# A change to a kernel

A Trainium2 kernel in raw Bass. Each change is traced through the code before it is run; then its result is given, and at the end why.

## The inputs

From the reference program:

~~~python
D_MODEL = 2048
BATCH = 1
SEQ = 256
DEPTH = 1
CHUNK = 64
Q_BLOCK = 128
MIX_WIDTH = D_MODEL
EPS = 1e-6
MLA_HEADS = 8
MLA_Q_LORA = 512
MLA_KV_LORA = 256
MLA_NOPE = 128
MLA_ROPE = 64
MLA_V = 128
ROPE_BASE = 10000.0
SB_HEADS = 8
SB_DIM = 64
FOX_HEADS = 8
FOX_DIM = 64
IN_SIZES = (MLA_Q_LORA, MLA_KV_LORA, MLA_ROPE, 3 * SB_HEADS * SB_DIM, 3 * FOX_HEADS * FOX_DIM, FOX_HEADS)
IN_WIDTH = MLA_Q_LORA + MLA_KV_LORA + MLA_ROPE + 3 * SB_HEADS * SB_DIM + 3 * FOX_HEADS * FOX_DIM + FOX_HEADS
OUT_SIZES = (MLA_HEADS * MLA_V, SB_HEADS * SB_DIM, FOX_HEADS * FOX_DIM)
D_FF = 4 * D_MODEL
kernel_name = 'hybrid_mla_stickbreak_fox_block'
_drawn_inputs = setup_inputs
def setup_inputs(seed: int = 0) -> dict:
    key = jax.random.key(seed)
    ks = jax.random.split(key, 20)
    n = jax.random.normal
    f32 = jnp.float32
    L, D = DEPTH, D_MODEL
    return {
        'x': n(ks[0], (BATCH, SEQ, D), f32),
        'c': n(ks[1], (BATCH, D), f32),
        'w_ada': n(ks[2], (L, D, 6 * D), f32) * (0.5 * D ** -0.5),
        'b_ada': n(ks[3], (L, 6 * D), f32) * 0.01,
        'norm_mix': 1.0 + 0.02 * n(ks[4], (L, D), f32),
        'w_in': n(ks[5], (L, D, IN_WIDTH), f32) * D ** -0.5,
        'q_norm': 1.0 + 0.02 * n(ks[6], (L, MLA_Q_LORA), f32),
        'w_uq': n(ks[7], (L, MLA_Q_LORA, MLA_HEADS * (MLA_NOPE + MLA_ROPE)), f32) * MLA_Q_LORA ** -0.5,
        'kv_norm': 1.0 + 0.02 * n(ks[8], (L, MLA_KV_LORA), f32),
        'w_ukv': n(ks[9], (L, MLA_KV_LORA, MLA_HEADS * (MLA_NOPE + MLA_V)), f32) * MLA_KV_LORA ** -0.5,
        'b_forget': 0.1 * n(ks[10], (L, FOX_HEADS), f32),
        'out_norm': 1.0 + 0.02 * n(ks[11], (L, MIX_WIDTH), f32),
        'w_out': n(ks[12], (L, MIX_WIDTH, D), f32) * MIX_WIDTH ** -0.5,
        'norm_ffn': 1.0 + 0.02 * n(ks[13], (L, D), f32),
        'w_ff1': n(ks[14], (L, D, D_FF), f32) * D ** -0.5,
        'w_ff2': n(ks[15], (L, D_FF, D), f32) * D_FF ** -0.5,
        'final_norm': 1.0 + 0.02 * n(ks[16], (D,), f32),
    }
def setup_inputs(seed=0):
    import zlib
    import numpy as np
    out = dict(_drawn_inputs(seed))
    spreads = {}
    factors = {'b_ada': 2.997,
     'norm_mix': 8.0,
     'q_norm': 8.0,
     'kv_norm': 8.0,
     'b_forget': 8.0,
     'out_norm': 21.845,
     'norm_ffn': 16.76,
     'final_norm': 24.563}
    for name, (base, spread) in spreads.items():
        noise = np.random.default_rng([zlib.crc32(name.encode()), seed]).standard_normal(out[name].shape)
        drawn = base * np.exp(spread * noise) if base else spread * noise
        out[name] = __import__('jax').numpy.asarray(drawn.astype(out[name].dtype))
    for name, factor in factors.items():
        out[name] = (out[name] * factor).astype(out[name].dtype)
    return out
~~~

## The kernel

This version passes the check below. Parts that the changes do not touch are left out, as marked.

~~~python
from contextlib import ExitStack
import numpy as np
import concourse.bass as bass
from concourse import mybir
P = 128
D, S, FF = 2048, 256, 8192
EPS = 1e-6
KT = D // P
H, QL, KVL, NOPE, ROPE, VD = 8, 512, 256, 128, 64, 128
DH = 64
CHUNK, ROPE_BASE = 64, 10000.0
MASKED = -1e30
BW = 512
UK = 2
UC = UK * BW
RING = 4
LAG = RING
AHEAD = LAG + RING
U_IN = 8 * (KT // UK)
U_UQ, U_UKV = 3 * (QL // P // UK), 4 * (KVL // P // UK)
U_LAT = U_UQ + U_UKV
LAT_ENDS = [1, 3, 5, 6, 7, 8, 9]
U_OUT = (D // BW) * (KT // UK)
HALF = FF // 2 // P
U_FF1 = (FF // 2 // BW) * (KT // UK)
U_FF2 = (D // BW) * (HALF // UK)
B_LAT = U_IN
B_OUT = B_LAT + U_LAT
B_FF = B_OUT + U_OUT
UNITS = B_FF + 2 * (U_FF1 + U_FF2)
AC = 1024
CPS = KT * (D // AC)
ADA = 4
SH_A, SC_A, G_A, SH_M, SC_M, G_M = range(6)
QT = KT // 4
QC = KT
A_GA, A_SHM, A_SCM, A_GM = (4 * QC + n * CPS for n in range(4))
Z_Q, Z_GA, Z_SHM, Z_SCM, Z_GM = (lambda q: q + 1), 5, 6, 7, 8
def use_in(q, blk):
    return 9 * q + 1 + blk
USE_LSTAT = 36
USE_LAT = 37
USE_ROT, USE_VM, USE_VS, USE_GA = 44, 45, 46, 47
USE_OT = 48
USE_SHM = 50
USE_OUT = 51
USE_FSTAT, USE_FMOD = 55, 56
USE_FF1A, USE_GM, USE_FF2A = 57, 65, 66
USE_FF1B, USE_FF2B, USE_END = 70, 78, 82
READY = {use: n + 1 for n, use in enumerate((
    0, 9, 18, 27, USE_LSTAT, USE_ROT, USE_VM, USE_VS, USE_GA, USE_OT, USE_OT + 1, USE_SHM,
    USE_FSTAT, USE_FMOD, USE_GM, USE_END))}
E_LAT, E_OUT, E_FF1A, E_FF2A, E_FF1B, E_FF2B = 32, 39, 43, 51, 55, 63
R_MIX, R_CQ, R_CKV, R_O, R_FFN = 0, 8, 10, 11, 19
C_C, C_B, C_MIX, C_FFN, C_OUT, C_FIN, C_QN, C_KVN, C_BF, C_ONE = np.cumsum(
    [0, KT, 6 * KT, KT, KT, KT, KT, QL // P, KVL // P, 1]).tolist()
C_END = C_ONE + P
K_ID, K_ROT, K_COS, K_SIN, K_FOX, K_SB, K_MLA, K_SEG, K_SEL = np.cumsum(
    [0, P, P, S, S, 3 * P, 3 * P, 3 * P, 3 * P]).tolist()
K_END = K_SEL + H
F32, F32R = mybir.dt.float32, mybir.dt.float32r
ALU, ACT, AX = mybir.AluOpType, mybir.ActivationFunctionType, mybir.AxisListType
SB, ML, FX, HEADS = 0, 1, 2, 3 * H
def kind(i):
    return i % 3
def place(i):
    return (0, 2, 1)[kind(i)] * H + i // 3
def width(i):
    return VD if kind(i) == ML else DH
def softmaxes(i):
    return i - (i + 2) // 3
T_CQ, T_CKV, T_KR, T_F, T_SB, T_FX = 0, 4, 6, 7, 8, 20
def hybrid_block(nc, xt_in, cols_in, consts_in, w_ada, weights, out):
    ctx = ExitStack()
    with ctx:
        def sb(name, shape, dt=F32, at=ctx):
            return at.enter_context(nc.sbuf_tensor(name, shape, dt))
        def sem(name):
            return ctx.enter_context(nc.semaphore(name))
        raw = sb("raw", [P, RING, UK, BW])
        w_hi = sb("w_hi", [P, RING, UK, BW], F32R)
        w_lo = sb("w_lo", [P, RING, UK, BW], F32R)
        xT = sb("xT", [P, KT, S])
        ada = sb("ada", [P, ADA, AC])
        accA = sb("accA", [P, D])
        tmp = sb("tmp", [P, 4, S])
        tmp2 = sb("tmp2", [P, 4, S])
        cols = sb("cols", [P, C_END])
        mod = sb("mod", [P, 6, KT])
        c_act = sb("c_act", [P, KT])
        gain = sb("gain", [P, KT])
        rstd = sb("rstd", [P, 2, S])
        small = sb("small", [P, 4 * KT])
        with ExitStack() as r:
            q_nope = sb("q_nope", [P, H, S], F32, r)
            k_nope = sb("k_nope", [P, H, S], F32, r)
            q_rope = sb("q_rope", [P, H // 2, S], F32, r)
            rope_raw = sb("rope_raw", [P, H // 2, S], F32, r)
            with ExitStack() as v:
                vT = sb("vT", [P, H, S], F32, v)
            o_tok0 = sb("o_tok0", [P, D], F32, r)
        hT = sb("hT", [P, KT, 2, S], F32R)
        with ExitStack() as r:
            foxA = sb("foxA", [P, S], F32, r)
            foxG = sb("foxG", [P, S], F32, r)
            foxB = sb("foxB", [P, 2, S], F32, r)
            pT = sb("pT", [P, 32, S], F32, r)
            consts = sb("consts", [P, K_END], F32, r)
            v_mla = sb("v_mla", [P, 2, H * VD], F32, r)
            o_tok1 = sb("o_tok1", [P, D], F32, r)
            with ExitStack() as v:
                lat = sb("lat", [P, 6, 2, S], F32R, v)
            zm = sb("zm", [P, 3, 3 * P], F32, r)
            el = sb("el", [P, 2, 3 * P], F32, r)
            stick = sb("stick", [P, 2, 3 * P], F32, r)
        act = sb("act", [P, HALF, 2, S], F32R)
        ssq = sb("ssq", [P, 4, S])
        sq = sb("sq", [P, 4, S])
        v_sb = pT[:, T_CQ:T_CQ + 4, :].rearrange("p a b -> p (a b)").rearrange("p (t n) -> p t n", t=2)
        v_fx = pT[:, T_SB + 8:T_SB + 12, :].rearrange("p a b -> p (a b)").rearrange("p (t n) -> p t n", t=2)
        o_tok = [o_tok0, o_tok1]
        ones = cols[:, C_ONE:C_ONE + P]
        ident = consts[:, K_ID:K_ID + P]
        def scratch(t):
            return t[:, :, :].rearrange("p a b -> p (a b)")
        probs = [scratch(tmp)[:, i * 384:i * 384 + 384] for i in range(2)]
        probsT = [scratch(tmp2)[:, i * 384:i * 384 + 384] for i in range(2)]
        osq = [scratch(t)[:, 768:1024] for t in (tmp, tmp2)]
        neg_max = small[:, 0:2]
        row = sb("row", [P, HEADS, 2])
        rinv = sb("rinv", [P, HEADS, 2])
        hss = sb("hss", [P, HEADS, 2])
        mx = sb("mx", [P, HEADS, 2])
        ps = [ctx.enter_context(nc.psum_tensor(f"ps{i}", [P, 4, 512], F32)) for i in range(2)]
        ld_cols, ld_x, ld_const, ld_out = sem("ld_cols"), sem("ld_x"), sem("ld_const"), sem("ld_out")
        raw_full = [sem(f"raw_full{i}") for i in range(RING)]
        ada_full = [sem(f"ada_full{i}") for i in range(ADA)]
        hi_done = sem("hi_done")
        lo_vec, lo_pool = sem("lo_vec"), sem("lo_pool")
        unit_used = sem("unit_used")
        psum_ready = sem("psum_ready")
        psum_free = sem("psum_free")
        tmp_ready = sem("tmp_ready")
        acc_done = sem("acc_done")
        silu_s, mod_s, gain_s = sem("silu_s"), sem("mod_s"), sem("gain_s")
        sum_s = sem("sum_s")
        gated = sem("gated")
        zeroed = sem("zeroed")
        part_added = sem("part_added")
        x_new = sem("x_new")
        sq_done, ssq_done = sem("sq_done"), sem("ssq_done")
        ms_s, rt_s, rstd_s = sem("ms_s"), sem("rt_s"), sem("rstd_s")
        t_ready, op_hi, op_lo = sem("t_ready"), sem("op_hi"), sem("op_lo")
        relu2, act_hi, act_lo = sem("relu2"), sem("act_hi"), sem("act_lo")
        lsq = sem("lsq")
        rope_s, rope_c = sem("rope_s"), sem("rope_c")
        va_s = sem("va_s")
        f_s, fa_s, fg_s, fb_s, fm_s = sem("f_s"), sem("fa_s"), sem("fg_s"), sem("fb_s"), sem("fm_s")
        a_sc, a_zm, a_mx, a_ab, a_ex, a_ln = (sem(n) for n in ("a_sc", "a_zm", "a_mx", "a_ab", "a_ex", "a_ln"))
        a_sp, a_scan, a_w, a_p, a_tr, a_pt, a_pv = (
            sem(n) for n in ("a_sp", "a_scan", "a_w", "a_p", "a_tr", "a_pt", "a_pv"))
        a_ri, a_o, a_sq, a_ss, a_n = (sem(n) for n in ("a_ri", "a_o", "a_sq", "a_ss", "a_n"))
        q_sc, fin_s = sem("q_sc"), sem("fin_s")
        block = ctx.enter_context(nc.Block())
        def lo_count(u0, step, it, j):
            return (u0 + j) // 2 + 1 + (step // 2) * it
        def lo_sem(u):
            return lo_vec if u % 2 == 0 else lo_pool
        def head_col(i):
            return VD * (i // 3) if kind(i) == ML else H * VD + DH * place(i)
        @block.sync
        def _(sp):
            def load_unit(u0, step, it, j, fresh=False):
                if not fresh:
                    sp.wait_ge(lo_sem(u0 + j), lo_count(u0 - RING, step, it, j))
                slot = (u0 + j) % RING
                sp.dma_start(raw[:, slot, :, :].rearrange("p k n -> p (k n)"),
                             weights[u0 + j + step * it, :, :]).then_inc(raw_full[slot], 16)
            def load_ada(a0, zeros, step, it, j, fresh=False):
                if not fresh:
                    sp.wait_ge(acc_done, a0 + j - ADA + 1 + zeros + step * it)
                slot = (a0 + j) % ADA
                sp.dma_start(ada[:, slot, :], w_ada[a0 + j + step * it, :, :]).then_inc(ada_full[slot], 16)
# ... lines 184 to 213 left out
            for j in range(ADA):
                load_ada(A_SHM, Z_GA, 0, 0, j)
            with sp.Fori(0, CPS // ADA) as it:
                for j in range(ADA):
                    load_ada(A_SHM + ADA, Z_SHM, ADA, it, j)
            with sp.Fori(0, U_OUT // RING) as it:
                for j in range(RING):
                    load_unit(B_OUT + AHEAD, RING, it, j)
                    load_ada(A_SCM + ADA, Z_SCM, RING, it, j)
            with sp.Fori(0, CPS // 4 - 1) as it:
                for j in range(8):
                    load_unit(B_FF + AHEAD, 8, it, j)
                    if j % 2 == 1:
                        load_ada(A_GM + ADA, Z_GM, ADA, it, j // 2)
            rest = B_FF + AHEAD + 2 * (CPS - ADA)
            with sp.Fori(0, (UNITS - rest) // RING) as it:
                for j in range(RING):
# ... lines 231 to 237 left out
        def _(sc):
            def hi(u0, step, it, j):
                slot = (u0 + j) % RING
                sc.wait_ge(raw_full[slot], 16 * ((u0 + j) // RING + 1) + (16 * step // RING) * it)
                if u0 + j >= RING:
                    sc.wait_ge(unit_used, u0 + j - RING + 1 + step * it)
                sc.activation(w_hi[:, slot, :, :], raw[:, slot, :, :], ACT.Copy).then_inc(hi_done, 1)
            def copy_low(use, used, step, it):
                sc.wait_ge(unit_used, used + step * it)
                sc.wait_ge(psum_free, use + 1 + 2 * it)
                sc.activation(tmp[:, :, :], ps[use % 2][:, :, S:2 * S], ACT.Copy).then_inc(tmp_ready, 1)
            def square(x_count, n, blk, n_blk, n_sq):
                sc.wait_ge(x_new, x_count + n)
                if n_sq:
                    sc.wait_ge(ssq_done, n_blk)
                sc.activation(sq[:, :, :], xT[:, bass.ds(blk, 4), :], ACT.Square).then_inc(sq_done, 1)
            def root(n, halves=1):
                sc.wait_ge(ms_s, n)
                sc.activation(rstd[:, 0:halves, :], rstd[:, 0:halves, :], ACT.Sqrt).then_inc(rt_s, 1)
            def operand_hi(n, dst, bias):
                sc.wait_ge(t_ready, n + 1)
                t = tmp[:, 2 * (n % 2):2 * (n % 2) + 2, :]
                if bias is None:
                    sc.activation(dst[:, :, 0, :], t, ACT.Copy).then_inc(op_hi, 1)
                else:
                    sc.activation(dst[:, 0, 0, :], t[:, 0, :], ACT.Identity, bias=bias[:, 0:1])
                    sc.activation(dst[:, 1, 0, :], t[:, 1, :], ACT.Identity, bias=bias[:, 1:2]).then_inc(op_hi, 1)
            sc.wait_ge(ld_cols, 16)
            sc.activation(c_act[:, :], cols[:, C_C:C_C + KT], ACT.Exp, scale=-1.0).then_inc(silu_s, 1)
            sc.wait_ge(ld_x, 16)
            for b in range(4):
# ... lines 269 to 290 left out
            for n in range(3):
                operand_hi(R_CQ + n, lat[:, 2 * n:2 * n + 2, :, :], None)
            fx = foxB[0:H, 0, :]
            fl = foxB[0:H, 1, :]
            sc.wait_ge(f_s, 1)
            sc.activation(fl, fx, ACT.Abs).then_inc(f_s, 1)
            sc.wait_ge(f_s, 2)
            sc.activation(fl, fl, ACT.Exp, scale=-1.0).then_inc(f_s, 1)
            sc.wait_ge(f_s, 3)
            sc.activation(fl, fl, ACT.Ln, bias=cols[0:H, C_ONE:C_ONE + 1]).then_inc(f_s, 1)
            sc.wait_ge(f_s, 6)
            sc.activation(foxG[32:32 + H, :], foxA[0:H, :], ACT.Copy, scale=-1.0).then_inc(fg_s, 1)
            for n, e in enumerate(LAT_ENDS):
                for u in range(LAG if n == 0 else LAT_ENDS[n - 1] + 1 + LAG, e + 1 + LAG):
                    hi(B_LAT, 0, 0, u)
                copy_low(USE_LAT + n, B_LAT + e + 1, 0, 0)
            sc.wait_ge(psum_ready, READY[USE_VM])
            sc.activation(v_mla[:, 0, :], ps[USE_VM % 2][:, 0:2, :].rearrange("p a b -> p (a b)"),
                          ACT.Copy).then_inc(va_s, 1)
            sc.wait_ge(psum_ready, READY[USE_VS])
            sc.activation(v_sb, ps[USE_VS % 2][:, 0:2, :], ACT.Copy).then_inc(va_s, 1)
            def soft_parts(i):
                n = i // 3
                e = el[:, n % 2, :]
                sc.wait_ge(a_zm, i + 1)
                if n >= 2:
                    sc.wait_ge(a_scan, n - 1)
                sc.activation(e, zm[:, i % 3, :], ACT.Abs).then_inc(a_ab, 1)
                sc.wait_ge(a_ab, n + 1)
                sc.activation(e, e, ACT.Exp, scale=-1.0).then_inc(a_ex, 1)
                sc.wait_ge(a_ex, n + 1)
                sc.activation(e, e, ACT.Ln, bias=cols[:, C_ONE:C_ONE + 1]).then_inc(a_ln, 1)
            def weights_of(i):
                p = probs[i % 2]
                if i >= 2:
                    sc.wait_ge(a_tr, i - 1)
                if kind(i) == SB:
                    sc.wait_ge(a_w, i // 3 + 1)
                    sc.activation(p, zm[:, i % 3, :], ACT.Exp).then_inc(a_p, 1)
                else:
                    sc.wait_ge(a_mx, 2 * softmaxes(i) + 2)
                    sc.activation(p[:, 0:P], zm[:, i % 3, 0:P], ACT.Exp, bias=mx[:, place(i), 0:1],
                                  accum_out=row[:, place(i), 0:1])
                    sc.activation(p[:, P:3 * P], zm[:, i % 3, P:3 * P], ACT.Exp, bias=mx[:, place(i), 1:2],
                                  accum_out=row[:, place(i), 1:2]).then_inc(a_p, 1)
            def copy_pt(i):
                sc.wait_ge(a_tr, i + 1)
                if i >= 2:
                    sc.wait_ge(a_pv, i - 1)
                sc.activation(probsT[i % 2], ps[0][:, 2 + i % 2, 0:3 * P], ACT.Copy).then_inc(a_pt, 1)
            for t in range(HEADS + 3):
                if t < HEADS and kind(t) == SB:
                    soft_parts(t)
                if 0 <= t - 2 < HEADS:
                    weights_of(t - 2)
                if 0 <= t - 3 < HEADS:
                    copy_pt(t - 3)
            sc.wait_ge(ms_s, 3)
            sc.activation(hss[:, :, :], hss[:, :, :], ACT.Sqrt).then_inc(rt_s, 1)
            for j in range(8):
                operand_hi(R_O + j, hT[:, 2 * j:2 * j + 2, :, :], None)
            with sc.Fori(0, 2) as it:
                for b in range(2):
                    for j in range(8):
                        hi(B_OUT + LAG, 16, it, 8 * b + j)
                    copy_low(USE_OUT + b, B_OUT + 8 * b + 8, 16, it)
                    square(b + 1, 2 * it, 4 * b + 8 * it, 4 + b + 2 * it, True)
            root(4)
            for j in range(8):
                if j == 0:
                    sc.wait_ge(mod_s, 10)
                operand_hi(R_FFN + j, hT[:, 2 * j:2 * j + 2, :, :], mod[:, SH_M, 2 * j:2 * j + 2])
            for half in range(2):
                base = B_FF + half * (U_FF1 + U_FF2)
                use1 = (USE_FF1A, USE_FF1B)[half]
                with sc.Fori(0, 4) as it:
                    for b in range(2):
                        for j in range(8):
                            hi(base + LAG, 16, it, 8 * b + j)
                        copy_low(use1 + b, base + 8 * b + 8, 16, it)
                        sc.wait_ge(relu2, 8 * half + b + 1 + 2 * it)
                        sc.activation(act[:, bass.ds(4 * b + 8 * it, 4), 0, :], tmp2[:, :, :],
                                      ACT.Copy).then_inc(act_hi, 1)
                use2 = (USE_FF2A, USE_FF2B)[half]
                def down(it, last=False):
                    for b in range(2):
                        for j in range(16):
                            if not (last and b == 1 and j >= 16 - LAG):
                                hi(base + U_FF1 + LAG, 32, it, 16 * b + j)
                        copy_low(use2 + b, base + U_FF1 + 16 * b + 16, 32, it)
                        if half == 1:
                            square(8 + b + 1, 2 * it, 4 * b + 8 * it, 8 + b + 2 * it, True)
# ... lines 383 to 390 left out
        def _(gp):
            def lo(u0, step, it, j):
                if (u0 + j) % 2 == 1:
                    slot = (u0 + j) % RING
                    gp.wait_ge(hi_done, u0 + j + 1 + step * it)
                    gp.tensor_tensor(w_lo[:, slot, :, :], raw[:, slot, :, :],
                                     w_hi[:, slot, :, :].bitcast(F32), ALU.subtract).then_inc(lo_pool, 1)
            def gate(n, n_it, blk, g, g_it):
                gp.wait_ge(sum_s, n + n_it)
                gp.tensor_tensor(tmp2[:, :, :], tmp2[:, :, :],
                                 mod[:, g, bass.ds(g_it, 4)].unsqueeze(2).to_broadcast([P, 4, S]),
                                 ALU.mult).then_inc(gated, 1)
                gp.wait_ge(gated, n + n_it)
                x = xT[:, bass.ds(blk, 4), :]
                gp.tensor_tensor(x, x, tmp2[:, :, :], ALU.add).then_inc(x_new, 1)
            def add_squares(n):
                gp.wait_ge(sq_done, n)
                gp.tensor_tensor(ssq[:, :, :], ssq[:, :, :], sq[:, :, :], ALU.add).then_inc(ssq_done, 1)
            gp.memset(ssq[:, :, :], 0.0).then_inc(zeroed, 1)
            gp.memset(pT[:, :, :], 0.0).then_inc(part_added, 1)
            gp.wait_ge(zeroed, 1)
            for b in range(4):
                add_squares(b + 1)
            for j in range(RING):
                lo(0, 0, 0, j)
            for q in range(4):
                with gp.Fori(0, 4) as it:
                    for b in range(2):
                        for j in range(2):
                            lo(QC * q + LAG, 4, it, 2 * b + j)
                        gp.wait_ge(psum_free, use_in(q, b) + 2 + 2 * it)
                        gp.wait_ge(part_added, 8 * q + b + 1 + 2 * it)
                        part = pT[:, bass.ds(4 * b + 8 * it, 4), :]
                        gp.tensor_tensor(part, part, tmp2[:, :, :], ALU.add).then_inc(part_added, 1)
            gp.memset(foxA[:, :], 0.0).then_inc(fm_s, 1)
            gp.memset(foxG[:, :], 0.0).then_inc(fm_s, 1)
            gp.wait_ge(fm_s, 2)
            gp.memset(foxA[32:32 + H, :], 1.0).then_inc(fm_s, 1)
            gp.wait_ge(fm_s, 3)
            gp.memset(foxG[0:H, :], 1.0).then_inc(fm_s, 1)
            gp.wait_ge(fm_s, 4)
            for j in range(LAG, U_LAT + LAG):
                lo(B_LAT, 0, 0, j)
            def stick_weight(i):
                gp.wait_ge(a_scan, i // 3 + 1)
                z = zm[:, i % 3, :]
                gp.tensor_tensor(z, z, stick[:, i // 3 % 2, :], ALU.subtract).then_inc(a_w, 1)
            def fox_operand(i):
                n = i // 3
                if n >= 2:
                    gp.wait_ge(a_sc, i - 5)
                gp.tensor_scalar(foxB[:, n % 2, :], foxG[:, :], consts[:, K_SEL + n:K_SEL + n + 1], None,
                                 ALU.mult).then_inc(fb_s, 1)
            def out_square(i):
                d = width(i)
                gp.wait_ge(a_o, i + 1)
                if i >= 2:
                    gp.wait_ge(a_ss, i - 1)
                for q in range(2):
                    o = o_tok[q][:, head_col(i):head_col(i) + d]
                    ins = gp.tensor_tensor(osq[i % 2][:, q * d:q * d + d], o, o, ALU.mult)
                ins.then_inc(a_sq, 1)
            for t in range(HEADS + 5):
                if t == 0:
                    gp.wait_ge(fg_s, 1)
                if t + 2 < HEADS and kind(t + 2) == FX:
                    fox_operand(t + 2)
                if 0 <= t - 1 < HEADS and kind(t - 1) == SB:
                    stick_weight(t - 1)
                if 0 <= t - 4 < HEADS:
                    out_square(t - 4)
            gp.wait_ge(a_n, 4)
            gp.memset(ssq[:, :, :], 0.0).then_inc(zeroed, 1)
            gp.wait_ge(zeroed, 2)
            with gp.Fori(0, 2) as it:
                for b in range(2):
                    for j in range(8):
                        lo(B_OUT + LAG, 16, it, 8 * b + j)
                    gate(b + 1, 2 * it, 4 * b + 8 * it, G_A, 4 * b + 8 * it)
                    add_squares(6 + b + 1 + 2 * it)
            gp.wait_ge(psum_ready, READY[USE_FSTAT])
            gp.memset(ssq[:, :, :], 0.0).then_inc(zeroed, 1)
            gp.wait_ge(zeroed, 3)
            for half in range(2):
                base = B_FF + half * (U_FF1 + U_FF2)
                with gp.Fori(0, 4) as it:
                    for j in range(16):
                        lo(base + LAG, 16, it, j)
                def down(it, last=False):
                    for b in range(2):
                        for j in range(16):
                            if not (last and b == 1 and j >= 16 - LAG):
                                lo(base + U_FF1 + LAG, 32, it, 16 * b + j)
                        gate(4 + 4 * half + b + 1, 2 * it, 4 * b + 8 * it, G_M, 4 * b + 8 * it)
                        if half == 1:
                            add_squares(10 + b + 1 + 2 * it)
                if half == 0:
                    with gp.Fori(0, 2) as it:
# ... lines 489 to 493 left out
        def _(ve):
            def lo(u0, step, it, j):
                if (u0 + j) % 2 == 0:
                    slot = (u0 + j) % RING
                    ve.wait_ge(hi_done, u0 + j + 1 + step * it)
                    ve.tensor_tensor(w_lo[:, slot, :, :], raw[:, slot, :, :],
                                     w_hi[:, slot, :, :].bitcast(F32), ALU.subtract).then_inc(lo_vec, 1)
            def add_chunk(a0, kt0, zeros, step, it, j):
                slot = (a0 + j) % ADA
                early = a0 < A_GA
                half = (a0 // QC) % 2 if early else (a0 + j) % 2
                kt = kt0 + j + step * it if early else kt0 + j // 2 + (step // 2) * it
                ve.wait_ge(ada_full[slot], 16 * ((a0 + j) // ADA + 1) + (16 * step // ADA) * it)
                ve.wait_ge(acc_done, a0 + j - (0 if early else 1) + zeros + step * it)
                dst = accA[:, half * AC:(half + 1) * AC]
                ve.scalar_tensor_tensor(out=dst, in0=ada[:, slot, :], scalar=c_act[:, bass.ds(kt, 1)],
                                        in1=dst, op0=ALU.mult, op1=ALU.add).then_inc(acc_done, 1)
            def clear_acc(halves, chunks, zeros):
                lo_h, hi_h = halves
                ve.memset(accA[:, lo_h * AC:hi_h * AC], 0.0).then_inc(acc_done, 1)
                ve.wait_ge(acc_done, chunks + zeros)
            def mean(use, bank, half, width):
                return ve.tensor_scalar(rstd[:, half, :], ps[use % 2][:, bank, 0:S], 1.0 / width, EPS,
                                        ALU.mult, ALU.add)
            def invert(n, done, halves=1):
                ve.wait_ge(rt_s, n)
                ve.reciprocal(rstd[:, 0:halves, :], rstd[:, 0:halves, :]).then_inc(rstd_s, 1)
                ve.wait_ge(rstd_s, done)
            def read_mod(use, bank, g, k0=0, n=KT, at=0):
                src = C_B + KT * g + k0
                return ve.tensor_tensor(mod[:, g, k0:k0 + n], ps[use % 2][:, bank, at:at + n],
                                        cols[:, src:src + n], ALU.add)
            def make_gain(g, c, k0=0, n=KT):
                ve.scalar_tensor_tensor(out=gain[:, k0:k0 + n], in0=mod[:, g, k0:k0 + n], scalar=1.0,
                                        in1=cols[:, c + k0:c + k0 + n], op0=ALU.add,
                                        op1=ALU.mult).then_inc(gain_s, 1)
            def slot_of(n):
                return tmp[:, 2 * (n % 2):2 * (n % 2) + 2, :]
            def scaled_pair(n, src, g, half):
                if n >= 2:
                    ve.wait_ge(op_lo, n - 1)
                for k in range(2):
                    ins = ve.scalar_tensor_tensor(out=slot_of(n)[:, k, :], in0=src[:, k, :], scalar=g[:, k:k + 1],
                                                  in1=rstd[:, half, :], op0=ALU.mult, op1=ALU.mult)
                ins.then_inc(t_ready, 1)
            def operand_lo(n, dst, bias):
                ve.wait_ge(op_hi, n + 1)
                if bias is None:
                    ve.tensor_tensor(dst[:, :, 1, :], slot_of(n), dst[:, :, 0, :].bitcast(F32),
                                     ALU.subtract).then_inc(op_lo, 1)
                else:
                    for k in range(2):
                        ins = ve.scalar_tensor_tensor(out=dst[:, k, 1, :], in0=slot_of(n)[:, k, :],
                                                      scalar=bias[:, k:k + 1], in1=dst[:, k, 0, :].bitcast(F32),
                                                      op0=ALU.add, op1=ALU.subtract)
                    ins.then_inc(op_lo, 1)
            def modulated_norm(r0, shift, j0, j1):
                for j in range(j0, j1 + 1):
                    if j < j1:
                        scaled_pair(r0 + j, xT[:, 2 * j:2 * j + 2, :], gain[:, 2 * j:2 * j + 2], 0)
                    if j > j0:
                        i = j - 1
                        operand_lo(r0 + i, hT[:, 2 * i:2 * i + 2, :, :], mod[:, shift, 2 * i:2 * i + 2])
            def sum_halves(dst, use, n_use, e, n_e, it, done):
                ve.wait_ge(tmp_ready, e + 1 + n_e * it)
                ve.tensor_tensor(dst, ps[use % 2][:, :, 0:S], tmp[:, :, :], ALU.add).then_inc(done, 1)
# ... lines 560 to 620 left out
            ve.wait_ge(f_s, 4)
            ve.scalar_tensor_tensor(out=fx, in0=fx, scalar=0.0, in1=fl, op0=ALU.min,
                                    op1=ALU.subtract).then_inc(f_s, 1)
            ve.wait_ge(f_s, 5)
# ... lines 625 to 628 left out
            for n, e in enumerate(LAT_ENDS):
# ... lines 630 to 633 left out
                sum_halves(dests[n], USE_LAT + n, 0, E_LAT + n, 0, 0, psum_free)
            for j in range(28, CPS):
                add_chunk(A_GA, 0, Z_GA, 0, 0, j)
            cos, sin = consts[:, K_COS:K_COS + S], consts[:, K_SIN:K_SIN + S]
            cos4 = cos.unsqueeze(1).to_broadcast([P, 4, S])
            sin4 = sin.unsqueeze(1).to_broadcast([P, 4, S])
            rot = ps[USE_ROT % 2]
            ve.tensor_tensor(q_rope[:, :, :], rope_raw[:, :, :], cos4, ALU.mult).then_inc(rope_s, 1)
            ve.tensor_tensor(rstd[:, 0, :], pT[:, T_KR, :], cos, ALU.mult).then_inc(rope_s, 1)
            ve.wait_ge(psum_ready, READY[USE_ROT])
            ve.tensor_tensor(tmp2[:, :, :], rot[:, 0:2, :].rearrange("p b (h t) -> p (b h) t", h=2), sin4,
                             ALU.mult).then_inc(rope_s, 1)
            ve.tensor_tensor(rstd[:, 1, :], rot[:, 2, 0:S], sin, ALU.mult).then_inc(rope_s, 1)
            ve.wait_ge(rope_s, 4)
            ve.sem_inc(psum_free, 1)
            ve.tensor_tensor(q_rope[:, :, :], q_rope[:, :, :], tmp2[:, :, :], ALU.add).then_inc(rope_c, 1)
            ve.tensor_tensor(pT[:, T_KR, :], rstd[:, 0, :], rstd[:, 1, :], ALU.add).then_inc(rope_c, 1)
            ve.wait_ge(va_s, 1)
            ve.tensor_copy(v_mla[:, 1, :], ps[USE_VM % 2][:, 2:4, :].rearrange("p a b -> p (a b)"))\
                .then_inc(psum_free, 1)
            ve.wait_ge(va_s, 2)
            ve.tensor_copy(v_fx, ps[USE_VS % 2][:, 2:4, :]).then_inc(psum_free, 1)
            ve.wait_ge(psum_ready, READY[USE_GA])
            read_mod(USE_GA, 0, G_A).then_inc(mod_s, 1)
            ve.wait_ge(mod_s, 9)
            ve.sem_inc(psum_free, 1)
            clear_acc((0, 2), A_SHM, Z_SHM)
            def masked_scores(i):
                s = ps[0][:, i % 2, 0:3 * P]
                z = zm[:, i % 3, :]
                ve.wait_ge(a_sc, i + 1)
                if i >= 3:
                    ve.wait_ge(a_p, i - 2)
                if kind(i) == ML:
                    ve.scalar_tensor_tensor(out=z, in0=s, scalar=(NOPE + ROPE) ** -0.5,
                                            in1=consts[:, K_MLA:K_MLA + 3 * P], op0=ALU.mult,
                                            op1=ALU.add).then_inc(a_zm, 1)
                else:
                    k = K_SB if kind(i) == SB else K_FOX
                    ve.tensor_tensor(z, s, consts[:, k:k + 3 * P], ALU.add).then_inc(a_zm, 1)
                if kind(i) != SB:
                    ve.wait_ge(a_zm, i + 1)
                    ve.tensor_reduce(mx[:, place(i), 0:1], z[:, 0:P], AX.X, ALU.max, negate=True).then_inc(a_mx, 1)
                    ve.tensor_reduce(mx[:, place(i), 1:2], z[:, P:3 * P], AX.X, ALU.max, negate=True).then_inc(a_mx, 1)
            def stick_sums(i):
                n = i // 3
                e, z, r = el[:, n % 2, :], zm[:, i % 3, :], stick[:, n % 2, :]
                ve.wait_ge(a_ln, n + 1)
                ve.scalar_tensor_tensor(out=e, in0=z, scalar=0.0, in1=e, op0=ALU.max,
                                        op1=ALU.add).then_inc(a_sp, 1)
                ve.wait_ge(a_sp, n + 1)
                if n >= 2:
                    ve.wait_ge(a_w, n - 1)
                ve.tensor_tensor_scan(r[:, ::-1], consts[:, K_SEG:K_SEG + 3 * P][:, ::-1], e[:, ::-1], 0.0,
                                      ALU.mult, ALU.add).then_inc(a_scan, 1)
            def read_output(i):
                d, c, at = width(i), head_col(i), place(i)
                ve.wait_ge(a_pv, i + 1)
                if kind(i) != SB:
                    ve.reciprocal(rinv[:, at, :], row[:, at, :]).then_inc(a_ri, 1)
                    ve.wait_ge(a_ri, softmaxes(i) + 1)
                for q in range(2):
                    o, src = o_tok[q][:, c:c + d], ps[1][:, i % 2, q * d:(q + 1) * d]
                    if kind(i) != SB:
                        ins = ve.tensor_scalar(o, src, rinv[:, at, q:q + 1], None, ALU.mult)
                    else:
                        ins = ve.tensor_copy(o, src)
                ins.then_inc(a_o, 1)
            def sum_squares(i):
                d = width(i)
                ve.wait_ge(a_sq, i + 1)
                ve.tensor_reduce(hss[:, place(i), :], osq[i % 2][:, 0:2 * d].rearrange("p (q d) -> p q d", q=2),
                                 AX.X, ALU.add).then_inc(a_ss, 1)
            for t in range(HEADS + 5):
                if t < HEADS:
                    masked_scores(t)
                if 0 <= t - 1 < HEADS and kind(t - 1) == SB:
                    stick_sums(t - 1)
                if 0 <= t - 4 < HEADS:
                    read_output(t - 4)
                if 0 <= t - 5 < HEADS:
                    sum_squares(t - 5)
                for j in range(min(CPS, CPS * t // 26), min(CPS, CPS * (t + 1) // 26)):
                    add_chunk(A_SHM, 0, Z_SHM, 0, 0, j)
            ve.wait_ge(a_ss, HEADS)
            narrow = hss[:, 0:2 * H, :]
            ve.tensor_scalar(narrow, narrow, 1.0 / DH, EPS, ALU.mult, ALU.add)
            ve.tensor_scalar(hss[:, 2 * H:HEADS, :], hss[:, 2 * H:HEADS, :], 1.0 / VD, EPS, ALU.mult,
                             ALU.add).then_inc(ms_s, 1)
            ve.wait_ge(rt_s, 3)
            ve.reciprocal(hss[:, :, :], hss[:, :, :]).then_inc(a_ri, 1)
            ve.wait_ge(a_ri, 2 * H + 1)
            for first, n, d, c in ((2 * H, H, VD, 0), (0, 2 * H, DH, H * VD)):
                for q in range(2):
                    o = o_tok[q][:, c:c + n * d].rearrange("p (h d) -> p h d", d=d)
                    ve.tensor_tensor(o, o, hss[:, first:first + n, q].unsqueeze(2).to_broadcast([P, n, d]),
                                     ALU.mult).then_inc(a_n, 1)
            for j in range(9):
                if j < 8:
                    use = USE_OT + j // 4
                    ve.wait_ge(psum_ready, READY[use])
                    ve.wait_ge(op_lo, R_O + j - 1)
                    ins = ve.tensor_tensor(slot_of(R_O + j),
                                           ps[use % 2][:, j % 4, :].rearrange("p (k t) -> p k t", k=2),
                                           cols[:, C_OUT + 2 * j:C_OUT + 2 * j + 2].unsqueeze(2).to_broadcast([P, 2, S]),
                                           ALU.mult)
                    ins.then_inc(t_ready, 1)
                    if j % 4 == 3:
                        ve.wait_ge(t_ready, R_O + j + 1)
                        ve.sem_inc(psum_free, 1)
# ... lines 744 to 769 left out
            for half in range(2):
# ... lines 771 to 774 left out
                with ve.Fori(0, 4) as it:
                    for b in range(2):
                        for j in range(8 * b, 8 * b + 8):
                            lo(base + LAG, 16, it, j)
                            if half == 0 and j % 2 == 1:
                                add_chunk(A_GM, 0, Z_GM, 8, it, 4 * b + j % 8 // 2)
                        sum_halves(tmp2[:, :, :], use1 + b, 2, e1 + b, 2, it, psum_free)
# ... lines 782 to 794 left out
                def down(it, last=False):
                    for b in range(2):
                        for j in range(16):
                            if not (last and b == 1 and j >= 16 - LAG):
                                lo(base + U_FF1 + LAG, 32, it, 16 * b + j)
                        if half == 0:
                            ve.wait_ge(x_new, 4 + b + 2 * it)
                        sum_halves(tmp2[:, :, :], use2 + b, 2, e2 + b, 2, it, sum_s)
                        ve.wait_ge(sum_s, 4 + 4 * half + b + 1 + 2 * it)
                        ve.sem_inc(psum_free, 1)
# ... lines 805 to 818 left out
        def _(pe):
            def take(use, n_use=0, it=0):
                if use >= 1:
                    pe.wait_ge(psum_free, use + n_use * it)
            def unit(u0, step, it, j, out_set, rhs, kt0, ready, first, last):
# ... lines 824 to 826 left out
                for k in range(UK):
                    for n in range(4):
                        pe.matmul(out_set[:, n, :], w_hi[:, slot, k, n * P:(n + 1) * P], rhs[:, kt0 + k, :, :],
                                  start=first and k == 0, stop=False)
                pe.wait_ge(lo_sem(u0 + j), lo_count(u0, step, it, j))
                for k in range(UK):
                    for n in range(4):
                        ins = pe.matmul(out_set[:, n, 0:S], w_lo[:, slot, k, n * P:(n + 1) * P],
                                        rhs[:, kt0 + k, 0, :], start=False, stop=last and k == UK - 1)
                ins.then_inc(unit_used, 1)
            def product(u0, step, it, j0, units, use, n_use, rhs, kt0, ready):
                take(use, n_use, it)
                for j in range(units):
                    unit(u0, step, it, j0 + j, ps[use % 2], rhs, kt0 + UK * j, ready(j), j == 0, j == units - 1)
            def column_sums(use, k0=0, n=KT):
                for k in range(n):
                    ins = pe.matmul(ps[use % 2][:, 0, k:k + 1], accA[:, (k0 + k) * P:(k0 + k + 1) * P],
                                    ones[:, 0:1], start=True, stop=True)
                ins.then_inc(psum_ready, 1)
            def token_sums(use, bank, src, n):
                for k in range(n):
                    ins = pe.matmul(ps[use % 2][:, bank, 0:S], ones, src[:, k, :], start=(k == 0), stop=(k == n - 1))
                return ins
# ... lines 850 to 892 left out
            def scores(i):
                s = ps[0][:, i % 2, :]
                n, tile, r = i // 3, i // 3 // 2, DH * (i // 3 % 2)
                if kind(i) != ML:
                    t0 = (T_SB if kind(i) == SB else T_FX) + tile
                    terms = [(pT[r:r + DH, t0, :], pT[r:r + DH, t0 + 4, :])]
                    if kind(i) == FX:
                        terms.append((foxA[:, :], foxB[:, n % 2, :]))
                else:
                    terms = [(q_nope[:, n, :], k_nope[:, n, :]),
                             (q_rope[r:r + DH, tile, :], pT[r:r + DH, T_KR, :])]
                if i >= 2:
                    pe.wait_ge(a_zm, i - 1)
                if kind(i) == FX:
                    pe.wait_ge(fb_s, n + 1)
                for q in range(2):
                    for m, (lhs, rhs) in enumerate(terms):
                        ins = pe.matmul(s[:, q * P:(2 * q + 1) * P],
                                        lhs[:, q * P:(q + 1) * P], rhs[:, 0:(q + 1) * P],
                                        start=(m == 0), stop=(m == len(terms) - 1))
                ins.then_inc(a_sc, 1)
            def transpose_p(i):
                pe.wait_ge(a_p, i + 1)
                if i >= 2:
                    pe.wait_ge(a_pt, i - 1)
                for b in range(3):
                    ins = pe.transpose(ps[0][:, 2 + i % 2, b * P:(b + 1) * P], probs[i % 2][:, b * P:(b + 1) * P],
                                       ident)
                ins.then_inc(a_tr, 1)
            def weigh_v(i):
                d, n = width(i), i // 3
                v = (v_sb, v_mla, v_fx)[kind(i)][:, :, n * d:(n + 1) * d]
                pe.wait_ge(a_pt, i + 1)
                if i >= 2:
                    pe.wait_ge(a_o, i - 1)
                o, pt = ps[1][:, i % 2, :], probsT[i % 2]
                pe.matmul(o[:, 0:d], pt[:, 0:P], v[:, 0, :], start=True, stop=True)
                pe.matmul(o[:, d:2 * d], pt[:, P:2 * P], v[:, 0, :], start=True, stop=False)
                pe.matmul(o[:, d:2 * d], pt[:, 2 * P:3 * P], v[:, 1, :], start=False, stop=True).then_inc(a_pv, 1)
            pe.wait_ge(psum_free, USE_GA + 2)
            pe.wait_ge(q_sc, 2)
            pe.wait_ge(rope_c, 2)
            pe.wait_ge(fg_s, 1)
            pe.wait_ge(fm_s, 4)
            for t in range(HEADS + 4):
                if t < HEADS:
                    scores(t)
                if 0 <= t - 3 < HEADS:
                    transpose_p(t - 3)
                if 0 <= t - 4 < HEADS:
                    weigh_v(t - 4)
            for k in range(KT):
                use = USE_OT + k // 8
                pe.wait_ge(a_n, 2 + 2 * (k // 8))
                for q in range(2):
                    c = (k % 2) * S + q * P
                    ins = pe.transpose(ps[use % 2][:, k % 8 // 2, c:c + P], o_tok[q][:, k * P:(k + 1) * P], ident)
                if k % 8 == 7:
                    ins.then_inc(psum_ready, 1)
            take(USE_SHM)
            pe.wait_ge(acc_done, A_SCM + Z_SHM)
            column_sums(USE_SHM)
            with pe.Fori(0, 2) as it:
                for b in range(2):
                    product(B_OUT, 16, it, 8 * b, 8, USE_OUT + b, 2, hT, 0, lambda j: (op_lo, R_O + j + 1))
            take(USE_FSTAT)
            pe.wait_ge(ssq_done, 8)
            token_sums(USE_FSTAT, 0, ssq, 4).then_inc(psum_ready, 1)
            take(USE_FMOD)
            pe.wait_ge(acc_done, A_GM + Z_SCM)
            column_sums(USE_FMOD)
            for half in range(2):
                base = B_FF + half * (U_FF1 + U_FF2)
                use1, use2 = ((USE_FF1A, USE_FF2A), (USE_FF1B, USE_FF2B))[half]
                with pe.Fori(0, 4) as it:
                    for b in range(2):
                        product(base, 16, it, 8 * b, 8, use1 + b, 2, hT, 0, lambda j: (op_lo, R_FFN + j + 1))
                if half == 0:
                    take(USE_GM)
                    pe.wait_ge(acc_done, A_GM + CPS + Z_GM)
                    column_sums(USE_GM)
                with pe.Fori(0, 2) as it:
# ... lines 975 to 980 left out
def feature_columns(v):
    return np.asarray(v).reshape(-1, P).T
# ... lines 983 to 1003 left out
def units_of(w):
    k, n = w.shape
    return w.reshape(k // (UK * P), UK, P, n // BW, BW).transpose(3, 0, 2, 1, 4).reshape(-1, P, UC)
def kernel(x, c, w_ada, b_ada, norm_mix, w_in, q_norm, w_uq, kv_norm, w_ukv, b_forget,
# ... lines 1008 to 1043 left out
    aps = [nc.dram_tensor(f"in_{n}", v.shape, F32, kind="ExternalInput").ap() for n, v in arrays.items()]
    y = nc.dram_tensor("y", (P, KT * S), F32, kind="ExternalOutput").ap()
# ... lines 1046 to 1050 left out
~~~

## The check

Each version is built for the chip and then run in the instruction-level simulator with its race detector on. The run must end, and the outputs must be finite and agree with the reference within bounds. A version can fail by a data race, a semaphore race, a deadlock, NaN or inf, wrong values, a read of memory that it has not written, or a refusal by the build. The simulator fills memory that was never written with NaN and refuses most reads of bytes that still belong to an earlier tile.

## Change 1, to the kernel above

~~~diff
--- before.py
+++ after.py
@@ -69,6 +69,9 @@
     return VD if kind(i) == ML else DH
 def softmaxes(i):
     return i - (i + 2) // 3
+SCORE, MASK, SOFT, STICK, WEIGH, TURN, COPY, MIX, READ, SUM = range(10)
+STEPS = HEADS + SUM
+ZM = WEIGH - MASK + 1
 T_CQ, T_CKV, T_KR, T_F, T_SB, T_FX = 0, 4, 6, 7, 8, 20
 def hybrid_block(nc, xt_in, cols_in, consts_in, w_ada, weights, out):
     ctx = ExitStack()
@@ -110,7 +113,7 @@
             o_tok1 = sb("o_tok1", [P, D], F32, r)
             with ExitStack() as v:
                 lat = sb("lat", [P, 6, 2, S], F32R, v)
-            zm = sb("zm", [P, 3, 3 * P], F32, r)
+            zm = sb("zm", [P, ZM, 3 * P], F32, r)
             el = sb("el", [P, 2, 3 * P], F32, r)
             stick = sb("stick", [P, 2, 3 * P], F32, r)
         act = sb("act", [P, HALF, 2, S], F32R)
@@ -315,7 +318,7 @@
                 sc.wait_ge(a_zm, i + 1)
                 if n >= 2:
                     sc.wait_ge(a_scan, n - 1)
-                sc.activation(e, zm[:, i % 3, :], ACT.Abs).then_inc(a_ab, 1)
+                sc.activation(e, zm[:, i % ZM, :], ACT.Abs).then_inc(a_ab, 1)
                 sc.wait_ge(a_ab, n + 1)
                 sc.activation(e, e, ACT.Exp, scale=-1.0).then_inc(a_ex, 1)
                 sc.wait_ge(a_ex, n + 1)
@@ -326,25 +329,25 @@
                     sc.wait_ge(a_tr, i - 1)
                 if kind(i) == SB:
                     sc.wait_ge(a_w, i // 3 + 1)
-                    sc.activation(p, zm[:, i % 3, :], ACT.Exp).then_inc(a_p, 1)
+                    sc.activation(p, zm[:, i % ZM, :], ACT.Exp).then_inc(a_p, 1)
                 else:
                     sc.wait_ge(a_mx, 2 * softmaxes(i) + 2)
-                    sc.activation(p[:, 0:P], zm[:, i % 3, 0:P], ACT.Exp, bias=mx[:, place(i), 0:1],
+                    sc.activation(p[:, 0:P], zm[:, i % ZM, 0:P], ACT.Exp, bias=mx[:, place(i), 0:1],
                                   accum_out=row[:, place(i), 0:1])
-                    sc.activation(p[:, P:3 * P], zm[:, i % 3, P:3 * P], ACT.Exp, bias=mx[:, place(i), 1:2],
+                    sc.activation(p[:, P:3 * P], zm[:, i % ZM, P:3 * P], ACT.Exp, bias=mx[:, place(i), 1:2],
                                   accum_out=row[:, place(i), 1:2]).then_inc(a_p, 1)
             def copy_pt(i):
                 sc.wait_ge(a_tr, i + 1)
                 if i >= 2:
                     sc.wait_ge(a_pv, i - 1)
                 sc.activation(probsT[i % 2], ps[0][:, 2 + i % 2, 0:3 * P], ACT.Copy).then_inc(a_pt, 1)
-            for t in range(HEADS + 3):
-                if t < HEADS and kind(t) == SB:
-                    soft_parts(t)
-                if 0 <= t - 2 < HEADS:
-                    weights_of(t - 2)
-                if 0 <= t - 3 < HEADS:
-                    copy_pt(t - 3)
+            for t in range(STEPS):
+                if 0 <= t - SOFT < HEADS and kind(t - SOFT) == SB:
+                    soft_parts(t - SOFT)
+                if 0 <= t - WEIGH < HEADS:
+                    weights_of(t - WEIGH)
+                if 0 <= t - COPY < HEADS:
+                    copy_pt(t - COPY)
             sc.wait_ge(ms_s, 3)
             sc.activation(hss[:, :, :], hss[:, :, :], ACT.Sqrt).then_inc(rt_s, 1)
             for j in range(8):
@@ -433,7 +436,7 @@
                 lo(B_LAT, 0, 0, j)
             def stick_weight(i):
                 gp.wait_ge(a_scan, i // 3 + 1)
-                z = zm[:, i % 3, :]
+                z = zm[:, i % ZM, :]
                 gp.tensor_tensor(z, z, stick[:, i // 3 % 2, :], ALU.subtract).then_inc(a_w, 1)
             def fox_operand(i):
                 n = i // 3
@@ -450,15 +453,14 @@
                     o = o_tok[q][:, head_col(i):head_col(i) + d]
                     ins = gp.tensor_tensor(osq[i % 2][:, q * d:q * d + d], o, o, ALU.mult)
                 ins.then_inc(a_sq, 1)
-            for t in range(HEADS + 5):
-                if t == 0:
-                    gp.wait_ge(fg_s, 1)
+            gp.wait_ge(fg_s, 1)
+            for t in range(STEPS):
                 if t + 2 < HEADS and kind(t + 2) == FX:
                     fox_operand(t + 2)
-                if 0 <= t - 1 < HEADS and kind(t - 1) == SB:
-                    stick_weight(t - 1)
-                if 0 <= t - 4 < HEADS:
-                    out_square(t - 4)
+                if 0 <= t - STICK < HEADS and kind(t - STICK) == SB:
+                    stick_weight(t - STICK)
+                if 0 <= t - READ < HEADS:
+                    out_square(t - READ)
             gp.wait_ge(a_n, 4)
             gp.memset(ssq[:, :, :], 0.0).then_inc(zeroed, 1)
             gp.wait_ge(zeroed, 2)
@@ -660,10 +662,10 @@
             clear_acc((0, 2), A_SHM, Z_SHM)
             def masked_scores(i):
                 s = ps[0][:, i % 2, 0:3 * P]
-                z = zm[:, i % 3, :]
+                z = zm[:, i % ZM, :]
                 ve.wait_ge(a_sc, i + 1)
-                if i >= 3:
-                    ve.wait_ge(a_p, i - 2)
+                if i >= ZM:
+                    ve.wait_ge(a_p, i - ZM + 1)
                 if kind(i) == ML:
                     ve.scalar_tensor_tensor(out=z, in0=s, scalar=(NOPE + ROPE) ** -0.5,
                                             in1=consts[:, K_MLA:K_MLA + 3 * P], op0=ALU.mult,
@@ -677,7 +679,7 @@
                     ve.tensor_reduce(mx[:, place(i), 1:2], z[:, P:3 * P], AX.X, ALU.max, negate=True).then_inc(a_mx, 1)
             def stick_sums(i):
                 n = i // 3
-                e, z, r = el[:, n % 2, :], zm[:, i % 3, :], stick[:, n % 2, :]
+                e, z, r = el[:, n % 2, :], zm[:, i % ZM, :], stick[:, n % 2, :]
                 ve.wait_ge(a_ln, n + 1)
                 ve.scalar_tensor_tensor(out=e, in0=z, scalar=0.0, in1=e, op0=ALU.max,
                                         op1=ALU.add).then_inc(a_sp, 1)
@@ -704,16 +706,16 @@
                 ve.wait_ge(a_sq, i + 1)
                 ve.tensor_reduce(hss[:, place(i), :], osq[i % 2][:, 0:2 * d].rearrange("p (q d) -> p q d", q=2),
                                  AX.X, ALU.add).then_inc(a_ss, 1)
-            for t in range(HEADS + 5):
-                if t < HEADS:
-                    masked_scores(t)
-                if 0 <= t - 1 < HEADS and kind(t - 1) == SB:
-                    stick_sums(t - 1)
-                if 0 <= t - 4 < HEADS:
-                    read_output(t - 4)
-                if 0 <= t - 5 < HEADS:
-                    sum_squares(t - 5)
-                for j in range(min(CPS, CPS * t // 26), min(CPS, CPS * (t + 1) // 26)):
+            for t in range(STEPS + 1):
+                if 0 <= t - MASK < HEADS:
+                    masked_scores(t - MASK)
+                if 0 <= t - STICK < HEADS and kind(t - STICK) == SB:
+                    stick_sums(t - STICK)
+                if 0 <= t - READ < HEADS:
+                    read_output(t - READ)
+                if 0 <= t - SUM < HEADS:
+                    sum_squares(t - SUM)
+                for j in range(CPS * t // (STEPS + 1), CPS * (t + 1) // (STEPS + 1)):
                     add_chunk(A_SHM, 0, Z_SHM, 0, 0, j)
             ve.wait_ge(a_ss, HEADS)
             narrow = hss[:, 0:2 * H, :]
@@ -934,13 +936,13 @@
             pe.wait_ge(rope_c, 2)
             pe.wait_ge(fg_s, 1)
             pe.wait_ge(fm_s, 4)
-            for t in range(HEADS + 4):
+            for t in range(STEPS):
                 if t < HEADS:
                     scores(t)
-                if 0 <= t - 3 < HEADS:
-                    transpose_p(t - 3)
-                if 0 <= t - 4 < HEADS:
-                    weigh_v(t - 4)
+                if 0 <= t - TURN < HEADS:
+                    transpose_p(t - TURN)
+                if 0 <= t - MIX < HEADS:
+                    weigh_v(t - MIX)
             for k in range(KT):
                 use = USE_OT + k // 8
                 pe.wait_ge(a_n, 2 + 2 * (k // 8))
~~~

### Trace

1. The diff in order, without judgement.
 - Constants: SCORE=0, MASK=1, SOFT=2, STICK=3, WEIGH=4, TURN=5, COPY=6, MIX=7, READ=8, SUM=9, STEPS=33, ZM=4-1+1=4.
 - `zm` goes from 3 to 4 slots of 384 floats. `el` and `stick` follow it in the same nested stack.
 - ScalarE: `soft_parts`, `weights_of` index `i % ZM`; loop over 33 steps at lags 2, 4, 6.
 - GpSimd: `stick_weight` index; `fg_s` wait moved before the loop; lags 3 and 8; `fox_operand(t + 2)` kept.
 - VectorE: `masked_scores` index and wait `a_p >= i - ZM + 1`; `stick_sums` index; 34 steps at lags 1, 3, 8, 9; `add_chunk(A_SHM...)` spread over 34.
 - TensorE: 33 steps at lags 0, 5, 7.

2. Loop coverage. The last head is i=23. ScalarE reaches `copy_pt(23)` at t=29, TensorE `weigh_v(23)` at 30, VectorE `read_output(23)` at 31 and `sum_squares(23)` at 32, GpSimd `out_square(23)` at 31. All lie inside the ranges. The chunk split gives 0 at t=0 and ends at 32*34//34=32=CPS, so every chunk is added once. The counts close.

3. Is the `zm` slot reuse ordered? `masked_scores(4)` takes slot 0 and waits for `a_p >= 1`, which is `weights_of(0)`. A middle trip, i=13, takes slot 1 and waits for 10, the ordinal of head 9. The last, i=23, waits for 20, head 19. `weights_of` is the last reader of a slot, and for a stick head it follows `a_w`, itself behind the scan. The line `ve.wait_ge(a_p, i - ZM + 1)` closes this.

4. Can the new lags deadlock? `masked_scores(i)` at step i+1 needs `weights_of(i-4)` of ScalarE step i. `soft_parts(i)` needs a scan of head i-6, VectorE step i-3. `weights_of(i)` at step i+4 needs the transpose of i-2 at step i+3. `transpose_p(i)` at i+5 needs `copy_pt(i-2)` at i+4. `copy_pt(i)` at i+6 needs `weigh_v(i-2)` at i+5. `weigh_v(i)` at i+7 needs `read_output(i-2)` at i+6. `out_square(i)` at i+8 needs `sum_squares(i-2)` at i+7. `scores(i)` needs `a_zm` of i-2 at i-1. No dependency points to a later step. Within a step, ScalarE step 5 puts `soft_parts(3)` before `weights_of(1)`; neither needs a later item. No cycle.

5. PSUM. `ps[0]` banks 0/1 carry scores, banks 2/3 transposes, `ps[1]` banks 0/1 outputs, guarded by `a_zm`, `a_pt`, `a_o`. The depth of two is unchanged and those waits are kept. GpSimd: `fox_operand(8)` waits for `a_sc >= 3`, head 2, the previous user of its `foxB` slot. Closed.

6. Does the bigger `zm` move anything? The nested stacks give back space on exit, so `act`, `ssq`, `sq`, `row` and the rest are laid over the region. Offsets from the region's start, in bytes per partition: `foxA` 0, `foxG` 1024, `foxB` 2048, `pT` 4096, `consts` 36864 (K_END=2312, 9248 B), `v_mla` 46112, `o_tok1` 54304, end 62496. `lat` is 12288 B from there and is released.
 - Before: `zm` 62496–67104, `el` –70176, `stick` –73248.
 - After: `zm` 62496–68640, `el` –71712, `stick` –74784.

7. What lies over it: `act` is 32*2*256*4=65536, so 0–65536; `ssq` –69632; `sq` –73728. Then the `ctx` tensors of 24*2*4=192 B each: `row` 73728–73920, `rinv` –74112, `hss` –74304, `mx` –74496. Before, `stick` ended 480 B below `row`. Now `stick` slot 1 is 73248–74784 and covers all four; `row` is its columns 120–167 and `mx` its columns 264–311.

8. Space. The front is 49152 (weights) + 16384 + 16384 + 8192 + 8192 = 98304; `cols` 1244, `mod` 384, `c_act` 64, `gain` 64, `rstd` 2048, `small` 256 make 102364; `hT` 32768 (the first region is also 32768) makes 135132. Adding 74784 gives 209916, plus small padding. The Trainium skill's SBUF page leaves about 208 KiB, 212992 B, after the descriptor scratch. The build is not out of space, so nothing stops the overlap there.

9. Are the overlapping tensors live together? `mx` and `row` are used by the softmax heads while `stick` is used by the stick heads. Slot 1 is first written by `stick_sums(3)`, VectorE step 6. Before it, VectorE step 6 ran `masked_scores(5)`, with `a_p >= 2`, so `weights_of(1)` is complete. The scan itself waits for `a_ln >= 2` (from `soft_parts(3)`, ScalarE step 5) and `a_sp >= 2`; n=1 takes no `a_w` wait.
 ScalarE step 6 runs `weights_of(2)`: it reads `mx[:, 8, :]` as bias and writes `row[:, 8, :]` through `accum_out`, giving `a_p` 3. Nothing on VectorE up to the scan requires 3. `weights_of(2)` waits for `a_mx >= 4`, `a_tr >= 1`, neither behind the scan. So the full-width scan write and the `mx` read and `row` write have no order: a race.

10. Could an indirect chain order them? PE work needed by VectorE there is `scores(5)` at step 5, before `transpose_p(2)` at step 7. `read_output` and `sum_squares` have not begun. No chain exists.

11. Values as well: `masked_scores(4)` writes `mx[:, 17, :]` at VectorE step 5; the scan at step 6 overwrites it. `weights_of(4)` comes after `weights_of(3)`, which waits for `a_w >= 2`, behind the scan, so it takes a stick sum as its bias. `row[:, 16, :]` of head 1 is also lost before `read_output(1)` at step 9. Values would be spoiled on every schedule.

12. Other overlaps. `ssq` and `sq` over `zm`, `el`, `stick`: GpSimd's clear of `ssq` after the heads comes after `a_n >= 4`, when every stick head is finished. Closed.

13. Weighing: step control and slot waits hold, but the shifted `stick` lands on live `row`, `rinv`, `hss` and `mx`. The unordered pair scan(3) against `weights_of(2)` is met during the run, before wrong values can be compared at the end. The forecast is a data race, with wrong values as the alternative.

Verdict before the run: it fails with a data race (chance of passing: 4 in 100).

### Result

The version failed with a data race.

~~~text
RaceCondition: Single-core race (core 0)
WRITE(stick) without proper synchronization with prior op READ(mx) which is Activation instruction #161, but this WRITE is only synchronized with Activation instructions through #160.
Prior Instruction I-1112 : ACT Activation wait:S[a_mx]>=4 out=[dt.float32@tmp_set:[[1024, 128], [1, 128]], dt.float32@row_set+16:[[48, 128], [1, 1]]] in=[dt.float32@zm_set+768:[[1536, 128], [1, 128]], dt.float32@mx_set+16:[[48, 128], [1, 1]], 1, 0] func=ActivationFunctionType.Exp 
Current Instruction I-3530 : DVE TensorScalarPtr wait:S[a_sp]>=2 out=[dt.float32@stick_set+767:[[768, 128], [-1, 384]]] in=[dt.float32@consts_set+2303:[[2312, 128], [-1, 384]], 0, dt.float32@el_set+767:[[768, 128], [-1, 384]]] op0=AluOpType.mult reverse0=False op1=AluOpType.add reverse1=False apply_transpose=False is_tensor_scalar_addr=False is_scalar_tensor_tensor=True is_tensor_tensor_scan=True negate_second_output=False  update:S[a_scan]++1
~~~

## Trying a fix

Steps 6, 7 and 9 found it: the message's scan, I-3530, writes `stick` slot 1, while I-1112, waiting for `a_mx` 4, reads `mx` column 16, the third entry. Allocating `row`, `rinv`, `hss` and `mx` before both overlaid regions removes every such overlap.

~~~diff
--- before.py
+++ after.py
@@ -95,4 +95,8 @@
         rstd = sb("rstd", [P, 2, S])
         small = sb("small", [P, 4 * KT])
+        row = sb("row", [P, HEADS, 2])
+        rinv = sb("rinv", [P, HEADS, 2])
+        hss = sb("hss", [P, HEADS, 2])
+        mx = sb("mx", [P, HEADS, 2])
         with ExitStack() as r:
             q_nope = sb("q_nope", [P, H, S], F32, r)
@@ -131,8 +135,4 @@
         osq = [scratch(t)[:, 768:1024] for t in (tmp, tmp2)]
         neg_max = small[:, 0:2]
-        row = sb("row", [P, HEADS, 2])
-        rinv = sb("rinv", [P, HEADS, 2])
-        hss = sb("hss", [P, HEADS, 2])
-        mx = sb("mx", [P, HEADS, 2])
         ps = [ctx.enter_context(nc.psum_tensor(f"ps{i}", [P, 4, 512], F32)) for i in range(2)]
         ld_cols, ld_x, ld_const, ld_out = sem("ld_cols"), sem("ld_x"), sem("ld_const"), sem("ld_out")
~~~

The four statistics tensors now lie below `hT`, so neither `stick` nor the released `lat` covers them. The region still peaks at 74784 bytes, and 768 bytes in front raise the total to 210684 plus small padding, below 212992. The four slots of `zm` and the lags of steps 3 to 5 remain. The main risk is a second fault hidden behind the first; the recounted waits show none. Chance of passing: 93 in 100.

The patched version passed the check.

The run shows that the layout fits and is free of the race in the simulator; the patched version was not run on a chip. The patch cures the fault with no added order and keeps the whole change, giving up only space sharing: 768 B now stand apart. One slip in the cause: "the third entry" is wrong; column 16 of `mx` is `place(2)` = 8, the ninth entry. No further place needs mending.

## Why change 1 failed

The rule comes from the code: a `with ExitStack() as r:` block gives its bytes back on exit, so later tensors lie over them and share bytes safely only if each is dead on the shared bytes while the block's tensor is in use there, with the two uses ordered. With three `zm` slots `stick` ended 480 B below `row`; that the two shared no byte was all that kept the scans off the statistics.

A chip would be harmed: the same scan overwrites `mx[:, 17, :]` before `weights_of(4)` reads it, on every schedule (not run).

The trace in hindsight. The trace's forecast of a data race was right. Steps 6, 7 and 9 decided it: step 6 moved `stick`, step 7 found the four later tensors under slot 1, and step 9 named the very pair that the detector stopped at. Recounted, these hold: 62496, 68640, 71712, 74784, columns 120–167 and 264–311, the 480 B margin, and 209916 B. The spoiled values of step 11, for head 4's `mx` and head 1's `row`, were not reached by the failing run, but follow from the code; the patched version has neither.

To carry over. When a buffer inside a released allocation block grows, add up the bytes of the block and of the tensors allocated after it, and check that every later tensor that now shares bytes with one of the block's tensors is dead on the shared bytes while that tensor is in use there, and that the two uses are ordered.
